# A change to a kernel

A Trainium2 kernel in Tile. Each change is traced through the code before it is run; then its result is given, and at the end why.

## The inputs

From the reference program:

~~~python
D_MODEL = 1024
BATCH = 1
SEQ = 2048
DEPTH = 1
DEC_BATCH = 1
DEC_SEQ = 32
PAST_LEN = 1024
CHUNK = 64
BAND_CHUNKS = 8
ATT_WINDOW = BAND_CHUNKS * CHUNK
A_HEADS = 8
A_HEAD_DIM = D_MODEL // 16
A_WIDTH = A_HEADS * A_HEAD_DIM
REL_MAX = 128
N_REL = (CHUNK - 1) + REL_MAX + 1
B_HEADS = 8
B_HEAD_DIM = D_MODEL // 16
B_WIDTH = B_HEADS * B_HEAD_DIM
B_QKV = 3 * B_WIDTH
CONV_W = 4
GDN_CHUNK = 64
SPLIT_SIZES = (A_WIDTH, A_WIDTH, A_WIDTH, A_WIDTH, B_QKV, B_WIDTH, B_HEADS, B_HEADS, D_MODEL, D_MODEL)
IN_DIM = 4 * A_WIDTH + B_QKV + B_WIDTH + 2 * B_HEADS + 2 * D_MODEL
ALPHA = (2 * DEPTH) ** 0.25
BETA = (8 * DEPTH) ** -0.25
LN_EPS = 1e-5
NORM_EPS = 1e-6
kernel_name = 'hybrid_chunkband_gdn_streaming_step'
~~~

The reference program's inputs, by name, type and shape:

~~~text
x_prompt: float32 [1, 2048, 1024]
x_sample: float32 [1, 32, 1024]
cache_attn_k: float32 [1, 1, 512, 8, 64]
cache_attn_v: float32 [1, 1, 512, 8, 64]
state_conv: float32 [1, 1, 3, 1536]
state_gdn: float32 [1, 1, 8, 64, 64]
ln0_g: float32 [1024]
ln0_b: float32 [1024]
w_in: float32 [1, 1024, 6160]
rel_bias: float32 [1, 8, 192]
conv_w: float32 [1, 4, 1536]
a_log: float32 [1, 8]
dt_bias: float32 [1, 8]
gdn_norm_w: float32 [1, 64]
w_branch_a: float32 [1, 512, 1024]
w_branch_b: float32 [1, 512, 1024]
w_out: float32 [1, 1024, 1024]
ln_g: float32 [1, 1024]
ln_b: float32 [1, 1024]
~~~

## The kernel

This version passes the check below. Parts that the changes do not touch are left out, as marked.

~~~python
import heapq
import math
from collections import deque
from contextlib import ExitStack
import concourse.bass as bass
import concourse.tile as tile
from concourse import mybir
from concourse._compat import with_exitstack
from concourse.masks import make_identity
F32 = mybir.dt.float32
F32R = mybir.dt.float32r
F16 = mybir.dt.float16
# ... lines 13 to 16 left out
PSUM = bass.MemoryType.PSUM
DRAM = bass.MemoryType.DRAM
P = 128
D = 1024
KD = D // P
# ... lines 22 to 24 left out
HALF = SEQ // 2
NH = 8
NP = NH // 2
HD = 64
# ... lines 29 to 66 left out
HS = (slice(0, HD), slice(HD, P))
# ... lines 68 to 70 left out
class Gate:
    def __init__(self, flow, n):
        self.flow, self.free, self.queue = flow, [0.0] * n, deque()
    def ask(self, s):
# ... lines 75 to 77 left out
        else:
            self.queue.append(s)
    def give(self):
# ... lines 81 to 85 left out
        else:
            self.free.append(t)
class Places(Gate):
# ... lines 89 to 94 left out
    def back(self, i):
        self.numbers.append(i)
        self.give()
class Mark:
    def __init__(self, flow):
        self.flow, self.at, self.queue = flow, None, []
    def ask(self, s):
        if self.at is None:
            self.queue.append(s)
# ... lines 104 to 107 left out
        self.at = self.flow.cur.clock
# ... lines 109 to 112 left out
class Queue:
    def __init__(self, flow):
        self.items, self.count = deque(), Gate(flow, 0)
    def put(self, x):
        self.items.append(x)
        self.count.give()
    def get(self):
        yield self.count
        return self.items.popleft()
class Flow:
# ... lines 123 to 128 left out
    def start(self, gen, at=None):
        self.push(Stream(gen, self.cur.clock if at is None else at))
    def run(self, until=None):
        outer = self.cur
        while self.heap and (until is None or until.at is None):
# ... lines 134 to 139 left out
            if what is None:
# ... lines 141 to 148 left out
        assert until is None or until.at is not None, "a stream waits for good"
    def spend(self, key, cost):
# ... lines 151 to 155 left out
        t = max(t, self.busy.get(key, 0.0)) + cost
        self.busy[key] = s.clock = t
        s.last = key
    def transfer(self, queue, size):
        start = max(self.cur.clock + 0.2, self.busy.get(queue, 0.0)) + 0.5
        self.busy[queue] = start
        end = max(start + 0.6, self.busy.get("DMA", 0.0)) + size / 360e3
# ... lines 163 to 166 left out
def width(ap):
    n = 1
    for k in ap.shape[1:]:
        n *= k
    return n
class Engine:
    def __init__(self, flow, eng, key):
        self.flow, self.eng, self.key, self.table = flow, eng, key, False
    def price(self, name, a, k):
        if self.key == "PE":
            n, m = width(a[2]), width(a[1])
            if name == "transpose":
                n = m = max(a[1].shape[0], m)
            if a[1].dtype == F16:
                return max(n / 2400.0, m / 4800.0)
            if a[1].dtype == F32R:
                return n / 2400.0
            return max(n, m) / (1200.0 if name == "transpose" else 600.0)
        ins = [k[x] for x in ("in_", "in0", "in1") if x in k] or list(a[1:2])
        out = k["out"] if "out" in k else a[0]
        n = width(ins[0] if name in ("bn_stats", "tensor_reduce") else out)
        far = any(getattr(x, "space", None) == PSUM for x in ins + [out])
        if self.key == "G":
            if k.get("op") == ALU.pow:
                return 0.55 + 0.125 * n
            return 0.03 + n / 1200.0 if name == "memset" else 0.1 + n / (960.0 if name == "affine_select" else 480.0)
        more = sum(not isinstance(k.get(x, 0.0), (int, float, type(None)))
                   for x in ("scale", "bias", "accum_out", "scalar1", "scalar2"))
        if self.key == "S":
            table = k.get("func") == AF.Ln
            if "func" in k and table != self.table and k["func"] != AF.Copy:
                self.table = table
                return 1.28 + self.price(name, a, k)
            return (0.05 if far else 0.093) + 0.093 * more + n / 1200.0
        fast = name in ("tensor_copy", "tensor_scalar") and not far
        return (0.125 if far else 0.068) + 0.06 * more * fast + n / (1920.0 if fast else 960.0)
    def __getattr__(self, name):
        f = getattr(self.eng, name)
        def call(*a, **k):
            r = f(*a, **k)
            self.flow.spend(self.key, self.price(name, a, k))
            return r
        setattr(self, name, call)
        return call
@with_exitstack
def trunk(ctx: ExitStack, tc: tile.TileContext, x_p, x_s, cache_k, cache_v, st_conv, st_gdn,
          ln0_g, ln0_b, w_in, w_ab, rel_rev, conv_w, a_log, dt_bias, gdn_w, w_a, w_b, w_out,
          ln_g, ln_b, y_p, y_s, nk_p, nv_p, nc_p, ng_p, nk_s, nv_s, nc_s, ng_s):
    nc = tc.nc
    ctx.enter_context(tc.manual_schedule())
    flow = Flow()
    V = Engine(flow, nc.vector, "V")
    S = Engine(flow, nc.scalar, "S")
    G = Engine(flow, nc.gpsimd, "G")
    PE = Engine(flow, nc.tensor, "PE")
    nc.scalar.preload_act_table_set("exp_and_others")
    def dma(dst, src, eng=nc.sync):
        eng.dma_start(dst, src)
        size = 2 if dst.dtype == F16 else 4
        n = size
        for k in dst.shape:
            n *= k
        n = max(n, n // (size * dst.shape[-1]) * 768)
        return flow.transfer("SP" if eng is nc.sync else "S", n)
    def turn(dst, src):
        nc.sync.dma_start_transpose(dst, src)
        n = 2 * P
        for k in dst.shape[1:]:
            n *= k
        flow.busy["SP"] = max(flow.busy.get("SP", 0.0), flow.cur.clock + 0.2) + 0.8
# ... lines 237 to 245 left out
    dram = ctx.enter_context(tc.tile_pool(name="dram", bufs=1, space=DRAM))
# ... lines 247 to 249 left out
    def open_banks(stack, name, **more):
        pool = stack.enter_context(tc.tile_pool(name=name, bufs=1, space=PSUM, reuse_waits="tile"))
        for k, n in more.items():
# ... lines 253 to 262 left out
    kst_dram = [dram.tile([P, 2, BAND], F16, name=f"kst_d{p}") for p in range(NP)]
# ... lines 264 to 273 left out
    state = const.tile([P, NP, HD], F32, name="state")
    state_s = const.tile([P, NP, HD], F32, name="state_s")
# ... lines 276 to 295 left out
        V.tensor_scalar(out=out, in0=ps[:, 0:1], scalar1=1e-24, scalar2=None, op0=ALU.add)
# ... lines 297 to 300 left out
        V.tensor_scalar(out=out.bitcast(I32), in0=out.bitcast(I32), scalar1=0x7F800000, scalar2=None,
                        op0=ALU.bitwise_and)
    def warm(sp):
        ones = sp.tile([P, 512], F16, name="ones")
        V.memset(ones[:], 1.0)
        ps = pt("w")
        while l_ready[0][7].at is None:
            yield flow.cur.clock + 0.45
            t = flow.cur.clock
            n = int(max(t - max(flow.busy.get("PE", 0.0), 0.4), 0.0) / (0.45 if t < 7.0 else 0.25))
            for _ in range(n):
# ... lines 312 to 326 left out
        V.scalar_tensor_tensor(out=top[:, 0], in0=ln0gT[:], scalar=-1.0, in1=ln0gT[:], op0=ALU.mult, op1=ALU.max)
        V.scalar_tensor_tensor(out=top[:, 1], in0=ln0bT[:], scalar=-1.0, in1=ln0bT[:], op0=ALU.mult, op1=ALU.max)
        V.scalar_tensor_tensor(out=top[:, 0], in0=top[:, 0], scalar=D ** 0.5, in1=top[:, 1], op0=ALU.mult, op1=ALU.add)
        V.tensor_tensor(out=top[:, 1], in0=top[:, 0], in1=top[:, 0], op=ALU.mult)
        V.tensor_reduce(out=h_scale[:, 0:1], in_=top[:, 1], axis=AX.X, op=ALU.add)
        yield
        yield from power(h_scale[:, 1:2], h_scale[:, 0:1])
        V.reciprocal(out=h_scale[:, 2:3], in_=h_scale[:, 1:2])
        V.tensor_scalar(out=h_scale[:, 3:4], in0=h_scale[:, 2:3], scalar1=0.5, scalar2=None, op0=ALU.mult)
        V.tensor_scalar(out=ln0gT[:], in0=ln0gT[:], scalar1=h_scale[:, 1:2], scalar2=None, op0=ALU.mult)
        V.tensor_scalar(out=ln0bT[:], in0=ln0bT[:], scalar1=h_scale[:, 1:2], scalar2=None, op0=ALU.mult)
# ... lines 338 to 365 left out
        V.tensor_scalar(out=gnw[:], in0=ps[:, 84:85], scalar1=0.5, scalar2=None, op0=ALU.mult)
# ... lines 367 to 369 left out
        V.tensor_scalar(out=nalog[:], in0=nalog[:], scalar1=-1.0, scalar2=None, op0=ALU.mult)
    def setup2(sp):
# ... lines 372 to 374 left out
        V.tensor_copy(ext[:, 0:512], rr[:, 0:1].to_broadcast([NH, 512]))
        V.tensor_copy(ext[:, 512:703], rr[:, 1:NREL])
        V.tensor_copy(ext[:, 703:768], rr[:, NREL - 1:NREL].to_broadcast([NH, 65]))
        yield
        dma(ext_row[:], ext[:])
    def spread():
        for h in range(NH):
            dma(ext_dram[h][:], ext_row[h:h + 1, :].to_broadcast([P, 768]))
# ... lines 383 to 386 left out
    def rsqrt(out, in_):
        G.tensor_tensor(out=out, in0=in_, in1=mhalf[0:in_.shape[0], 0:in_.shape[1]], op=ALU.pow)
    hT = [None, None]
    scaled = mark()
    h_ready, l_ready = ([[mark() for _ in range(9)] for _ in range(2)] for _ in range(2))
    h_free = [gate(1), gate(1)]
    SPLIT = 512
    def build_h(half, xpool, nx):
# ... lines 395 to 400 left out
        tiles = [(n + P - 1) // P for n in sizes]
        def free(b):
            yield h_free[b]
            w = SPLIT if b == 0 else HALF + DEC - SPLIT
            hT[half][b] = [hpool.tile([P, KD, w], F16, tag=f"{x}{b}", name=f"{x}{half}{b}") for x in ("hi", "lo")]
            freed[b].done()
        def one(b, t, rows):
# ... lines 408 to 417 left out
            V.bn_aggr(out=mv[:rows, gt, :], in_=st[:rows])
# ... lines 419 to 423 left out
            V.tensor_scalar(out=xt[:rows], in0=xt[:rows], scalar1=mv[:rows, gt, 0:1],
                            scalar2=mv[:rows, gt, 1:2], op0=ALU.subtract, op1=ALU.mult)
            yield freed[b]
            hi, lo = hT[half][b]
            todo = [2, 2, 2]
            def part(q):
# ... lines 430 to 438 left out
                todo[0] -= 1
                if not todo[0]:
# ... lines 441 to 461 left out
                todo[1] -= 1
                if not todo[1]:
                    h_ready[half][gt - half * 8].done()
                yield
                (V if q == 0 and half == 1 else G).tensor_tensor(out=lo[:, ks, c0:c0 + rows], in0=m,
                                                                 in1=hv_, op=ALU.subtract)
                t_gate.give()
                yield
                todo[2] -= 1
                if not todo[2]:
# ... lines 472 to 498 left out
    def fetch(jobs):
        for job in jobs:
# ... lines 501 to 503 left out
            raw = raws[place]
            if job.cols < P:
                G.memset(raw[:], 0.0)
                yield
            for c0, part in job.src:
                for k0 in range(0, KD, 4):
                    t = dma(raw[:, k0:k0 + 4, c0:c0 + part.shape[2]], part[:, k0:k0 + 4, :])
            q_raw.put((job, raw, place, t))
# ... lines 512 to 514 left out
        for _ in range(NRAW):
# ... lines 516 to 521 left out
    def load_rows(w, k, to, ready):
# ... lines 523 to 526 left out
        for c in range(2):
            hi, lo = to(c)
            flow.start(split(hi, lo, wr[:, c * 512:(c + 1) * 512], both[c], V if k % 2 else G, t + SLACK, ready(c)))
        yield
    def load_o():
        for g in h_free:
            yield g
        for i in range(2):
            for name, some in zip(("hi", "lo"), wo):
                t = hpool.tile([P, 2, D], F32R, tag=f"{name}{i}", bufs=1, name=f"wo{name}{i}")
                some += [t[:, 0], t[:, 1]]
# ... lines 538 to 545 left out
        V.reciprocal(out=half_, in_=w_scale[:, wid:wid + 1])
        yield
        V.tensor_scalar(out=inv, in0=half_, scalar1=h_scale[:, 2:3], scalar2=None, op0=ALU.mult)
        V.tensor_scalar(out=half_, in0=half_, scalar1=h_scale[:, 3:4], scalar2=None, op0=ALU.mult)
    started = []
    def divide():
        while True:
            job, raw, place, t = yield from q_raw.get()
            if job.own:
                hi, lo = job.own
            else:
                yield w_gate
                hi = wpool.tile([P, KD, P], F16, tag="whi", bufs=2, name="whi")
                lo = wpool.tile([P, KD, P], F16, tag="wlo", bufs=2, name="wlo")
            sc = w_scale[:, job.wid:job.wid + 1]
            yield t + (SLACK if len(started) > 4 else 0.0)
            started.append(job)
            if job.half == 0:
                S.activation(out=hi[:], in_=raw[:], func=AF.Square, accum_out=w_sq[:])
# ... lines 565 to 567 left out
            src, main = raw[:, :, 0:job.cols], hi[:, :, 0:job.cols]
            S.activation(out=src, in_=src, func=AF.Copy, scale=sc)
            for i in range(2):
# ... lines 571 to 574 left out
                for q in range(0, 4, 2):
                    G.tensor_tensor(out=rest_[:, q:q + 2], in0=src[:, 4 * i + q:4 * i + q + 2],
                                    in1=main[:, 4 * i + q:4 * i + q + 2], op=ALU.subtract)
# ... lines 578 to 584 left out
        job.evac, slots = make[0](*job.key[1:])
# ... lines 586 to 592 left out
    def multiply():
        while True:
            some, todo = [], [(0, 0)]
            while todo:
                bi, which = todo.pop(0)
                if which == len(some):
                    some.append((yield from q_w.get()))
                    job = some[which][0]
                    if which == 0:
                        todo = [(b, w) for b in range(len(job.blocks)) for w in range(1 + job.two)][1:]
# ... lines 603 to 605 left out
                job, wh, wl = some[which]
# ... lines 607 to 640 left out
    def split(hi, lo, wr, give, eng, t, m):
# ... lines 642 to 644 left out
        eng.tensor_tensor(out=lo, in0=wr, in1=hi.bitcast(F32), op=ALU.subtract)
# ... lines 646 to 653 left out
    def leave():
        for _ in range(2):
# ... lines 656 to 688 left out
    def phase_b(half):
        stack = ExitStack()
        open_banks(stack, f"psb{half}", x=2, o=2)
        bp = stack.enter_context(tc.tile_pool(name=f"bp{half}", bufs=1, reuse_waits="tile"))
# ... lines 693 to 697 left out
        def hv(t, h):
            return t[h * HD:(h + 1) * HD]
        def bdv(t, h, nch):
            return t[h * HD:(h + 1) * HD, 0:nch, h * HD:(h + 1) * HD]
        def bcast(ap, nch):
            return ap.unsqueeze(2).to_broadcast([ap.shape[0], nch, HD])
        def diag(name, bufs):
            ts = []
            for i in range(bufs):
                t = bp.tile([P, 8, P], F32, name=f"{name}{i}")
                ts.append(t)
            return ts
        zeroed = mark()
        def zeros():
            for t in [t for some in (k_bd, qk_bd, q_bd, kd_bd, u_bd) for t in some]:
                V.memset(t[:], 0.0)
                yield flow.cur.clock + ZERO
            zeroed.done()
        k_bd, qk_bd = (diag(n, NPAR) for n in ("k_bd", "qk_bd"))
        q_bd, kd_bd, u_bd = (diag(n, NSIDE) for n in ("q_bd", "kd_bd", "u_bd"))
        pd = [dram.tile([32, 1024], F32, name=f"sol_p{half}{i}") for i in range(2 * NP)]
        ud = [dram.tile([32, 1024], F32, name=f"sol_u{half}{i}") for i in range(2 * NP)]
        p_cs, v_ts = ([bp.tile([P, 8, HD], F32, name=f"{x}{i}") for i in range(NSIDE)] for x in ("p_c", "v_t"))
        col = bp.tile([P, 2, NP, nch_all], F32, name="col")
        negc = bp.tile([P, NP, nch_all], F32, name="negc")
# ... lines 723 to 725 left out
        def block(p, b):
# ... lines 727 to 729 left out
            k.prep, k.side, k.out = mark(), mark(), mark()
            if p is None:
# ... lines 732 to 745 left out
        if last:
            order.append(sample)
            sample.qk = bp.tile([P, 2, NP * CH], F32, name="qk_s")
            sample.v = bp.tile([P, NP * CH], F32, name="v_s")
            sample.z = bp.tile([P, NP, DEC], F32, name="z_s")
            G.memset(sample.qk[:], 0.0)
            G.memset(sample.v[:], 0.0)
        for n, k in enumerate(order):
# ... lines 754 to 757 left out
        todo, decays, q_sys = Queue(flow), Queue(flow), Queue(flow)
        def job_ab():
            raw = raw_s = None
            def decay(bi, c0, n):
                w = max(n, CH)
                ab = raw[:, c0:c0 + w] if bi < 2 else raw_s[:, 0:w]
                t1 = bp.tile([P, 512], F32, tag="ex", bufs=1, name="row1")[0:NH]
                t2 = bp.tile([P, 8, HD], F32, tag="e_in", bufs=1, name="row2")[0:NH].rearrange("p c i -> p (c i)")
                yield tail_slot
                reset = bp.tile([P, 512], F32, tag="po", bufs=2, name="reset")[0:NH]
                G.memset(reset, 1.0)
                G.memset(chunked(reset)[:, :, 0:1], 0.0)
                if n < w:
                    V.memset(t2[:, n:w], 0.0)
                a = ab[0:NH, 0:n]
                be = ab[32:40, 0:n]
# ... lines 774 to 781 left out
                V.tensor_tensor_scan(out=ab[0:NH, 0:w], data0=reset[:, 0:w], data1=t2[:, 0:w], initial=0.0,
# ... lines 783 to 785 left out
                t = dma(gc_dram[:, half * HALF + c0:half * HALF + c0 + w], ab[0:NH, 0:w])
# ... lines 787 to 789 left out
                for c in range(nb):
                    for h in range(2):
                        PE.matmul(cps[HS[h], c, :], ab[0:40, c * CH:(c + 1) * CH], ident[0:40, 0:40],
# ... lines 793 to 796 left out
                        V.tensor_copy(col[HS[h], qn, :, cb:cb + nb],
                                      cps[HS[h], :, r0 + h:r0 + NH:2].rearrange("p c n -> p n c"))
                bank["b"].give()
                yield
                nv = negc[:, :, cb:cb + nb]
                S.activation(out=nv, in_=col[:, 0, :, cb:cb + nb], func=AF.Exp)
                V.tensor_scalar(out=nv, in0=nv, scalar1=-1.0, scalar2=None, op0=ALU.mult)
                if bi == len(AB_BLOCKS[half]) - 1:
                    yield t
                    decay_done.done()
            def evac(bi, c0, n, gcol, ps):
                nonlocal raw, raw_s
                if bi == 0:
                    raw = bp.tile([P, 32, 32], F32, tag="sys_p", bufs=2, name="ab")[:].rearrange("p j i -> p (j i)")
                    G.memset(raw[0:40, 0:HALF], 0.0)
                    if last:
                        raw_s = bp.tile([P, CH], F32, name="ab_s")
                        V.memset(raw_s[:], 0.0)
                ab = raw[:, c0:c0 + n] if bi < 2 else raw_s[:, 0:n]
                inv = w_inv[:, 48:49]
                S.activation(out=ab[0:40], in_=ps[HD:HD + 40, 0:n], func=AF.Copy, scale=inv[HD:HD + 40])
                yield
                V.scalar_tensor_tensor(out=ab[0:40], in0=ps[0:40, 0:n], scalar=inv[0:40], in1=ab[0:40], op0=ALU.mult,
                                       op1=ALU.add)
                bank["pj"].give()
                yield
                V.tensor_scalar(out=ab[0:NH], in0=ab[0:NH], scalar1=dtb[:], scalar2=None, op0=ALU.add)
                S.activation(out=ab[32:40], in_=ab[32:40], func=AF.Tanh, scale=0.5)
                yield
                decays.put(lambda: decay(bi, c0, n))
            return evac, ()
        def conv(raw, f, n, out):
            acc = bp.tile([P, 512], F32, tag="acc", bufs=1, name="acc")
            S.activation(out=acc[:, 0:n], in_=raw[:, 0:n], func=AF.Copy, scale=cwT[:, f, 0:1])
            yield
            for t in range(1, 4):
                V.scalar_tensor_tensor(out=acc[:, 0:n], in0=raw[:, t:t + n], scalar=cwT[:, f, t:t + 1],
                                       in1=acc[:, 0:n], op0=ALU.mult, op1=ALU.add)
                yield
            e = bp.tile([P, 512], F32, tag="e", bufs=1, name="e")
# ... lines 837 to 840 left out
        def worker(todo):
            while True:
                f = yield from todo.get()
                yield from f()
        def job_conv(p, i):
            f = 4 * i + p
            raw = raw_s = None
            def begin():
                nonlocal raw, raw_s
                raw = bp.tile([P, 3 + HALF], F32, tag="raw", bufs=2, name=f"raw{p}{i}")
                G.tensor_copy(raw[:, 0:3], carry[:, f, :])
                if last:
                    raw_s = bp.tile([P, 3 + DEC], F32, tag="raw_s", bufs=2, name=f"raws{p}{i}")
                    G.tensor_copy(raw_s[:, 0:3], carry_s[:, f, :])
            def finish(b):
                k = blocks[p][b]
                if i == 0:
                    yield qk_slots
                    k.qk = bp.tile([P, 2, 512], F32, tag="qk", bufs=NQK, name=f"qk{p}{b}")
                if i == 2:
                    yield v_slots
                    k.v = bp.tile([P, 512], F32, tag="v", bufs=2, name=f"v{p}{b}")
                yield from conv(raw[:, b * 512:b * 512 + 515], f, 512, k.qk[:, i, :] if i < 2 else k.v[:])
                if i:
                    (k.qk_ready if i == 1 else k.v_ready).done()
                if b == 1:
                    G.tensor_copy(carry[:, f, :], raw[:, HALF:HALF + 3])
                    if last:
                        G.tensor_copy(carry_s[:, f, :], raw_s[:, DEC:DEC + 3])
# ... lines 870 to 874 left out
            def evac(bi, c0, n, gcol, ps):
# ... lines 876 to 879 left out
                S.activation(out=raw[:, 3 + c0:3 + c0 + m], in_=ps[:, 0:m], func=AF.Copy, scale=inv)
# ... lines 881 to 884 left out
                if bi == 0:
                    todo.put(lambda: finish(0))
                elif bi == len(BLOCKS[half]) - 1:
                    todo.put(lambda: finish(1))
# ... lines 889 to 912 left out
        def prep():
            yield decay_done
            for k in order:
                yield e_slot
                nch = k.nch
                n = nch * CH
                gcb = k.gcb = bp.tile([P, 512], F32, tag="gcb", bufs=1, name="gcb")
                g0 = half * HALF
                for h in range(2):
                    if k.p is None:
                        src = gc_dram[:].rearrange("(p h) t -> h p t", h=2)[h:h + 1, :, SEQ:SEQ + CH]
                        t = dma(chunked(gcb[HS[h], 0:n]), src.to_broadcast([HD, NP, CH]))
                    else:
                        c0 = g0 + k.b * 512
                        t = dma(gcb[HS[h], 0:n], gc_dram[2 * k.p + h:2 * k.p + h + 1, c0:c0 + n].to_broadcast([HD, n]))
                yield t
                e_in = k.e_in = bp.tile([P, 8, HD], F32, tag="e_in", bufs=1, name="e_in")
                V.tensor_tensor(out=e_in[:, 0:nch], in0=chunked(gcb[:, 0:n]), in1=bcast(k.gcol, nch), op=ALU.subtract)
                yield
                for h in range(2):
                    for c in range(0, nch, 4):
                        G.affine_select(out=hv(e_in, h)[:, c:c + 4], in_=hv(e_in, h)[:, c:c + 4],
                                        pattern=[[0, 4], [1, HD]], base=0, channel_multiplier=-1,
                                        compare_op=ALU.is_ge, fill=NEG)
                yield
                S.activation(out=e_in[:, 0:nch], in_=e_in[:, 0:nch], func=AF.Exp)
                yield
                k.sc = bp.tile([P, 4, 8], F32, tag="sc", bufs=9, name="sc")
                s_k, s_l = (k.sc[:, i, 0:nch] for i in (2, 3))
                V.tensor_tensor(out=s_k, in0=chunked(gcb[:, 0:n])[:, :, CH - 1], in1=k.gcol, op=ALU.subtract)
                ex = k.ex = bp.tile([P, 512], F32, tag="ex", bufs=1, name="ex")
                S.activation(out=ex[:, 0:n], in_=gcb[:, 0:n], func=AF.Exp)
                S.activation(out=s_k, in_=s_k, func=AF.Exp)
                yield
                V.tensor_copy(s_l, chunked(ex[:, 0:n])[:, :, CH - 1])
                k.prep.done()
        def lengths(k, i, ss, ps, sq):
# ... lines 950 to 952 left out
            for c in range(nch):
                PE.matmul(ps[0:HD, c * 2:c * 2 + 2], sq[:, c, :], sel[:], start=True, stop=True)
            yield
            sv = ps[0:HD, 0:16].rearrange("p (c h) -> p c h", h=2)
# ... lines 957 to 963 left out
        def by_token(src, nch, put):
# ... lines 965 to 970 left out
            for o in range(2):
                for h in range(2):
                    put(o, h, ps[HS[o], 0:m * P].rearrange("p (c a d) -> p c a d", a=2, d=HD)[:, :, h, :])
# ... lines 974 to 977 left out
        def side(k, ss):
            nch = k.nch
            n = nch * CH
            G.tensor_tensor(out=k.sc[:, 0, 0:nch], in0=ss[:, 1, 0:nch], in1=expo[:, 1, 0:nch], op=ALU.pow)
# ... lines 982 to 988 left out
            swap = bp.tile([P, 2, 8], F32, tag="low", bufs=3, name="swap")
# ... lines 990 to 992 left out
            def scale(i, o, h):
                x = k.sc[HS[h], 2 * i, o:nch:2] if o == h else swap[HS[o], i, o:nch:2]
                return x.unsqueeze(2).to_broadcast([HD, nch // 2, HD])
            def put_k(o, h, v):
                V.tensor_tensor(out=k.kdb[HS[h], o:nch:2, HS[h]], in0=v, in1=scale(1, o, h), op=ALU.mult)
            def put_v(o, h, v):
                x = scale(0, o, h)
                if k.p is None:
# ... lines 1001 to 1011 left out
            if k.p is not None:
                qk_slots.give()
            G.tensor_tensor(out=k.rr[:, 0:nch], in0=ss[:, 0, 0:nch], in1=expo[:, 0, 0:nch], op=ALU.pow)
            yield k.v_ready
            yield from by_token(k.v, nch, put_v)
            if k.p is not None:
                v_slots.give()
            k.side.done()
        def local():
            for k in order:
                yield from system(k)
        def system(k):
# ... lines 1024 to 1027 left out
            yield k.prep
# ... lines 1029 to 1036 left out
            ss = bp.tile([P, 2, 8], F32, tag="ss", bufs=9, name="ss")
            k.rr = bp.tile([P, 8], F32, tag="rr", bufs=9, name="rr")
# ... lines 1039 to 1042 left out
            inv = bp.tile([P, 8], F32, tag="inv", bufs=2, name="inv")
# ... lines 1044 to 1048 left out
            e_p = k.gcb[:].rearrange("p (c i) -> p c i", i=HD)
            V.tensor_tensor(out=e_p[:, 0:nch], in0=e_in[:, 0:nch], in1=bcast(s_p, nch), op=ALU.mult)
            yield
            for g0 in range(0, nch, 4):
# ... lines 1053 to 1059 left out
                pv = ps[:, 0:(g1 - g0) * P].rearrange("p (c a d) -> p c a d", a=2, d=HD)
# ... lines 1061 to 1063 left out
                    V.tensor_tensor(out=qkb[HS[h], g0:g1, HS[h]], in0=hv(pv, h)[:, :, 0, :],
                                    in1=hv(e_in, h)[:, g0:g1], op=ALU.mult)
                bank["b"].give()
                yield
            dv = pd[k.n % (2 * NP)][:].rearrange("(c k) (j i) -> k j c i", k=4, i=32)
            for q in range(4):
                b = q % 2
                t = dma(dv[q][:, 0:nch], p_c[q * 32:q * 32 + 32, 0:nch, b * 32:b * 32 + 32])
            q_sys.put((k, t))
            flow.start(side(k, ss))
        def solve():
            while True:
                k, t = yield from q_sys.get()
                sys_p = bp.tile([P, 32, 32], F32, tag="sys_p", bufs=2, name="sys_p")
                sys_u = bp.tile([P, 8, 32], F32, tag="sys_u", bufs=2, name="sys_u")
                sys_t = bp.tile([P, 8, 32], F32, tag="sys_t", bufs=2, name="sys_t")
                G.memset(sys_u[:], 0.0)
                for g in range(4):
                    G.memset(sys_u[g * 32:(g + 1) * 32].rearrange("p r i -> p (r i)")[:, g::36], 1.0)
                yield t
                p0 = pd[k.n % (2 * NP)][:]
                for g in range(4):
                    t = dma(sys_p[g * 32:(g + 1) * 32].rearrange("p j i -> p (j i)"),
                            bass.AP(p0.tensor, p0.offset, [[1024, 32], [1, 1024]]))
                yield t
                yield from substitute(sys_p, sys_u, sys_t)
                for g in range(4):
                    t = dma(ud[k.n % (2 * NP)][:].rearrange("s (r g i) -> g s r i", g=4, i=32)[g], sys_u[g * 32:(g + 1) * 32])
                flow.start(inverse(k, t))
        def substitute(sys_p, sys_u, sys_t):
            for j in range(31):
                nr = j // 4 + 1
                w = 31 - j
                if nr == 1:
                    V.tensor_scalar(out=sys_t[:, 0, 0:w], in0=sys_p[:, j, j + 1:32], scalar1=sys_u[:, 0, j:j + 1],
                                    scalar2=None, op0=ALU.mult)
                else:
                    V.tensor_tensor(out=sys_t[:, 0:nr, 0:w], in0=sys_u[:, 0:nr, j:j + 1].to_broadcast([P, nr, w]),
                                    in1=sys_p[:, j:j + 1, j + 1:32].to_broadcast([P, nr, w]), op=ALU.mult)
                yield
                V.tensor_tensor(out=sys_u[:, 0:nr, j + 1:32], in0=sys_u[:, 0:nr, j + 1:32],
                                in1=sys_t[:, 0:nr, 0:w], op=ALU.subtract)
                yield
        def inverse(k, t):
            k.un = yield from u_slots.take()
            k.ub = u_bd[k.un]
            nch, ub, p_c = k.nch, k.ub, k.p_c
            u0 = ud[k.n % (2 * NP)][:]
            yield t
            tu = bp.tile([P, 8, 32], F32, tag="tu", bufs=1, name="tu")
            t = dma(tu[:, 0:nch], bass.AP(u0.tensor, u0.offset, [[32, P], [4096, nch], [1, 32]]))
            yield t
            tu_t = bp.tile([P, 8, 32], F32, tag="tu_t", bufs=1, name="tu_t")
            V.transpose(out=tu_t[:, 0:nch], in_=tu[:, 0:nch])
            for h in range(2):
                for b in range(2):
                    r0 = h * HD + b * 32
                    S.copy(out=ub[r0:r0 + 32, 0:nch, r0:r0 + 32], in_=tu[r0:r0 + 32, 0:nch])
            yield
            z_c = bp.tile([P, 8, 32], F32, tag="z_c", bufs=1, name="z_c")
            yield bank["b"]
            ps = pt("b")
            for h in range(2):
                r0 = h * HD
                for c in range(nch):
                    PE.matmul(ps[r0 + 32:r0 + 64, c * 32:(c + 1) * 32], p_c[r0:r0 + 32, c, 32:64], tu_t[r0:r0 + 32, c, :],
                              start=True, stop=True)
            yield
            for h in range(2):
                r0 = h * HD + 32
                S.activation(out=z_c[r0:r0 + 32, 0:nch], func=AF.Copy, scale=-1.0,
                             in_=ps[r0:r0 + 32, 0:nch * 32].rearrange("p (c i) -> p c i", i=32))
            yield
            for h in range(2):
                r0 = h * HD + 32
                for c in range(nch):
                    PE.matmul(ps[r0 - 32:r0, 256 + c * 32:256 + (c + 1) * 32], z_c[r0:r0 + 32, c, :],
                              tu[r0:r0 + 32, c, :], start=True, stop=True)
            yield
            for h in range(2):
                r0 = h * HD
                S.copy(out=ub[r0:r0 + 32, 0:nch, r0 + 32:r0 + 64],
                       in_=ps[r0:r0 + 32, 256:256 + nch * 32].rearrange("p (c i) -> p c i", i=32))
            bank["b"].give()
            p_slots.back(k.pn)
            yield k.side
            k.ready.done()
        x_banks = places(2)
        xb, ob_ = ([pt(x) for _ in range(2)] for x in "xo")
        left = [len(order)]
        def outputs(m, x, os_, vc=None, end=None):
            PE.matmul(os_, m, x, start=vc is None, stop=vc is not None)
            yield
            if vc is not None:
# ... lines 1158 to 1160 left out
        def chain(some):
            for k in some:
# ... lines 1163 to 1165 left out
                xs, ys, ds_ = (xb[xn][:, i * HD:(i + 1) * HD] for i in range(3))
                os_ = ob_[xn][:, 0:HD]
                for c in range(k.nch):
                    st = k.state[c]
                    vc = v_t[:, c if k.p is None else c % 4 * 2 + c // 4, :]
                    PE.matmul(xs, k.kb[:, c, :], st, start=True, stop=True)
                    yield
                    r = bp.tile([P, HD], F32, tag=f"r{xn}", bufs=2, name="r")
# ... lines 1174 to 1178 left out
                    vn = bp.tile([P, HD], F32, tag=f"vn{xn}", bufs=2, name="vn")
# ... lines 1180 to 1191 left out
        def tail(k):
# ... lines 1193 to 1195 left out
            sq = bp.tile([P, 512], F32, tag="po", bufs=2, name="sqo")
            S.activation(out=chunked(sq[:, 0:n]), in_=k.v_t[:, 0:nch], func=AF.Square)
            yield
            ms = bp.tile([P, 3, 8], F32, tag="ms", bufs=2, name="ms")
# ... lines 1200 to 1202 left out
            if k.p is not None:
                m1, lens = m1.rearrange("p (j a) -> p a j", a=2), lens.rearrange("p (a j) -> p a j", a=2)
            V.tensor_scalar(out=m1, in0=lens, scalar1=0.5 * HD ** -0.5, scalar2=None, op0=ALU.mult)
# ... lines 1206 to 1211 left out
            V.tensor_scalar(out=m0, in0=m0, scalar1=1.0 / HD, scalar2=NORM_EPS, op0=ALU.mult, op1=ALU.add)
# ... lines 1213 to 1217 left out
            for c in range(0, nch, 2):
                G.tensor_tensor(out=k.v_t[:, c:c + 2], in0=k.v_t[:, c:c + 2], in1=bcast(m2[:, c:c + 2], 2), op=ALU.mult)
# ... lines 1220 to 1222 left out
            if k.p is None:
                gb = bp.tile([P, NP, DEC], F32, tag="gs", bufs=1, name="gs")
# ... lines 1225 to 1237 left out
            else:
                gb = bp.tile([P, 2, 4 * CH], F32, tag="po", bufs=2, name="gb")
# ... lines 1240 to 1247 left out
                gz = bp.tile([P, 1], F32, tag="gz", bufs=2, name="gz")
# ... lines 1249 to 1259 left out
            if k.p is None:
                yield
                for q in range(NP):
                    dma(g_dram[1][q][:, SEQ:T], gb[:, q, :])
            tail_slot.give()
            left[0] -= 1
            if not left[0]:
                done.done()
        def make(p, i):
            if p is None:
                return job_ab()
            return job_conv(p, i) if i < 3 else job_z(p)
        for g in (zeros(), worker(todo), worker(decays), prep(), local(), solve(), solve()):
            flow.start(g)
        for some in blocks + ([[sample]] if last else []):
            flow.start(chain(some))
        return stack, make, done
    def phase_a(half):
        stack = ExitStack()
        open_banks(ctx if half else stack, f"psa{half}", a=3, c=1)
        ap = stack.enter_context(tc.tile_pool(name=f"ap{half}", bufs=1, reuse_waits="tile"))
        last = half == 1
        base = BAND if last else 0
        KW = base + HALF
        done = mark()
# ... lines 1285 to 1288 left out
        parts = [ap.tile([P, 2, 512], F16, name=f"part{i}") for i in range(NPART)]
        part_slots = places(NPART)
        def divide_rows(ps, m, his, los, leave):
# ... lines 1292 to 1294 left out
            for h in range(2):
                V.scalar_tensor_tensor(out=los[h], in0=ps[HS[h], 0:m], scalar=SMALL, in1=his[h],
                                       op0=ALU.mult, op1=ALU.subtract)
# ... lines 1298 to 1301 left out
        for i in range(2):
            t = ap.tile([P, 2, HALF], F16, name=f"ql{i}")
            for h in range(2):
                G.memset(t[HS[1 - h], h], 0.0)
            low_q.append(t)
        pairs = []
        for p in range(NP):
            k = Pair()
            k.p = p
            k.v, k.k, k.q, k.z, k.b = mark(), mark(), mark(), [mark() for _ in BLOCKS[half]], [mark(), mark()]
            k.v_s_done, k.sampled, k.unit_known = mark(), mark(), mark()
            k.tiles = {}
            pairs.append(k)
        def biases():
            for k in pairs:
                k.bias = []
                for h in range(2):
                    yield bias_slots[h]
                    b = ap.tile([P, KEYS], F32, tag=f"bias{h}", bufs=2 - h, name=f"bias{k.p}{h}")
                    k.bias.append(b)
                    e = ext_dram[2 * k.p + h][:]
                    yield dma(b[:], bass.AP(e.tensor, e.offset + 127, [[767, P], [1, KEYS]]))
# ... lines 1324 to 1329 left out
        def rows_out(buf, src, n, dst, p, more=None):
            full, cs = n // P, slice(p * P, (p + 1) * P)
            some = [(t, min(P, n - t)) for t in range(0, n, P)]
            some = [(src[:, t:t + m], m, dst[t:t + m, cs]) for t, m in some]
            if more:
                some.append((more[0], DEC, more[1][:, cs]))
            yield bank["b"]
            ps = pt("b")
            for i, (x, m, _) in enumerate(some):
# ... lines 1339 to 1341 left out
            for i, (x, m, _) in enumerate(some):
# ... lines 1343 to 1348 left out
            for i, (x, m, to) in enumerate(some):
# ... lines 1350 to 1352 left out
        def job_v(k):
            p = k.p
            vf = vt = t0 = None
            def begin():
                nonlocal vf, vt, t0
                vf = ap.tile([P, KW + DEC], F32, tag="vf", bufs=1, name=f"vf{p}")
                k.vt = vt = ap.tile([P, KW // 512, 2, 4, P], F16, tag="vt", bufs=2, name=f"vt{p}")
                t0 = dma(vf[:, 0:BAND], v_dram[p][:]) if last else 0.0
            def rest():
# ... lines 1362 to 1370 left out
                landed = [mark() for _ in range(0, KW // P, 4)]
                for t in range(0, KW // P, 4):
# ... lines 1373 to 1377 left out
                    V.scalar_tensor_tensor(out=both[:, 1], in0=src, scalar=vsc[:], in1=both[:, 0], op0=ALU.mult,
                                           op1=ALU.subtract)
# ... lines 1380 to 1410 left out
        def job_k(k):
            p = k.p
            kst = t0 = None
            def begin():
                nonlocal kst, t0
                k.kst = kst = ap.tile([P, 2, KW], F16, tag="kst", bufs=2, name=f"kst{p}")
                k.k_s = ap.tile([P, DEC], F32, tag="k_s", bufs=2, name=f"ks{p}") if last else None
                t0 = dma(kst[:, :, 0:BAND], kst_dram[p][:]) if last else 0.0
            def evac(bi, c0, n, gcol, ps):
# ... lines 1420 to 1447 left out
                if kr is not None:
# ... lines 1449 to 1452 left out
        def job_q(k):
            p = k.p
            qd = ql = None
            def begin():
# ... lines 1457 to 1459 left out
                V.tensor_scalar(out=u[:, 0:1], in0=u[:, 0:1], scalar1=HD ** -0.5 / SMALL ** 2, scalar2=None, op0=ALU.mult)
# ... lines 1461 to 1463 left out
                V.tensor_scalar(out=u[:, 3:4], in0=u[:, 3:4], scalar1=HD ** -0.5, scalar2=None, op0=ALU.mult)
                k.unit_known.done()
                k.qd = qd = ap.tile([P, 2, HALF], F16, tag="qd", bufs=2, name=f"qd{p}")
# ... lines 1467 to 1519 left out
        pus = [ap.tile([P, 2 * KEYS], F16, name=f"pu{i}") for i in range(NPU)]
        pts = [ap.tile([P, 10, P], F16, name=f"pt{i}") for i in range(NPT)]
# ... lines 1522 to 1551 left out
        def score(h, k, t, w, place, before, turn_):
# ... lines 1553 to 1560 left out
            for i, (s0, sn) in enumerate(pieces):
# ... lines 1562 to 1589 left out
            (G if (t + h) % 2 else V).tensor_tensor(out=both[:, nkc:2 * nkc], in0=sb[:, 0:nkc], in1=both[:, 0:nkc],
                                                    op=ALU.subtract)
# ... lines 1592 to 1597 left out
        def product(h, k, t, gt, w, pu, place, nk, kc, at):
# ... lines 1599 to 1603 left out
            if w.og is None:
# ... lines 1605 to 1610 left out
            for i in range(nk):
                kt = kc // P + i
                oc = w.ps[:, h * HD:(h + 1) * HD]
# ... lines 1614 to 1814 left out
    def last_weights():
        x_t = []
        for _ in range(3):
            yield x_slots
            x_t.append(fp.tile([P, D], F32, tag="xt", bufs=5, name="wr")[:])
# ... lines 1820 to 1887 left out
        for br, some in units:
# ... lines 1889 to 2076 left out
        V.scalar_tensor_tensor(out=xt[:rows], in0=xt[:rows], scalar=mv[:rows, gt, 0:1], in1=rowv["l0g"][:rows],
                               op0=ALU.subtract, op1=ALU.mult)
        yield
        V.scalar_tensor_tensor(out=xt[:rows], in0=xt[:rows], scalar=mv[:rows, gt, 1:2], in1=rowv["l0b"][:rows],
                               op0=ALU.mult, op1=ALU.add)
# ... lines 2082 to 2093 left out
        V.bn_stats(out=w.st[:rows, c, :], in_=xt[:rows, cs])
# ... lines 2095 to 2100 left out
        V.bn_aggr(out=m2[:rows], in_=w.st[:rows])
        V.tensor_scalar(out=m2[:rows, 1:2], in0=m2[:rows, 1:2], scalar1=LN_EPS, scalar2=None, op0=ALU.add)
# ... lines 2103 to 2134 left out
    for half in range(2):
# ... lines 2136 to 2140 left out
        if half:
            wr_pool.append(ctx.enter_context(tc.tile_pool(name="wr0", bufs=1)))
# ... lines 2143 to 2161 left out
    fp = ctx.enter_context(tc.tile_pool(name="fp", bufs=1, reuse_waits="tile"))
# ... lines 2163 to 2168 left out
    for some, more in zip(wo, late_wo):
# ... lines 2170 to 2209 left out
~~~

## The check

Each version is built for the chip and then run in the instruction-level simulator with its race detector on. The run must end, and the outputs must be finite and agree with the reference within bounds. A version can fail by a data race, a semaphore race, a deadlock, NaN or inf, wrong values, a read of memory that it has not written, or a refusal by the build. The simulator fills memory that was never written with NaN and refuses most reads of bytes that still belong to an earlier tile. Tile gives a tile its slot at its first write; tiles of one tag take their slots in the order in which the code first writes them, while other ready work may be reordered; a deadlock over slots is found when the kernel is built.

## Change 1, to the kernel above

~~~diff
--- before.py
+++ after.py
@@ -807,7 +807,7 @@
             def evac(bi, c0, n, gcol, ps):
                 nonlocal raw, raw_s
                 if bi == 0:
-                    raw = bp.tile([P, 32, 32], F32, tag="sys_p", bufs=2, name="ab")[:].rearrange("p j i -> p (j i)")
+                    raw = bp.tile([P, 2, 32, 32], F32, tag="sys_p", bufs=1, name="ab")[:, 0].rearrange("p j i -> p (j i)")
                     G.memset(raw[0:40, 0:HALF], 0.0)
                     if last:
                         raw_s = bp.tile([P, CH], F32, name="ab_s")
@@ -1073,36 +1073,48 @@
             flow.start(side(k, ss))
         def solve():
             while True:
-                k, t = yield from q_sys.get()
-                sys_p = bp.tile([P, 32, 32], F32, tag="sys_p", bufs=2, name="sys_p")
-                sys_u = bp.tile([P, 8, 32], F32, tag="sys_u", bufs=2, name="sys_u")
-                sys_t = bp.tile([P, 8, 32], F32, tag="sys_t", bufs=2, name="sys_t")
-                G.memset(sys_u[:], 0.0)
+                some = [(yield from q_sys.get())]
+                if some[0][0].p is not None:
+                    some.append((yield from q_sys.get()))
+                n = len(some)
+                sys_p = bp.tile([P, 2, 32, 32], F32, tag="sys_p", bufs=1, name="sys_p")
+                sys_u = bp.tile([P, 2, 8, 32], F32, tag="sys_u", bufs=1, name="sys_u")
+                sys_t = bp.tile([P, 2, 8, 32], F32, tag="sys_t", bufs=1, name="sys_t")
+                G.memset(sys_u[:, 0:n], 0.0)
                 for g in range(4):
-                    G.memset(sys_u[g * 32:(g + 1) * 32].rearrange("p r i -> p (r i)")[:, g::36], 1.0)
+                    for b in range(n):
+                        G.memset(sys_u[g * 32:(g + 1) * 32, b].rearrange("p r i -> p (r i)")[:, g::36], 1.0)
+                for _, t in some:
+                    yield t
+                for b, (k, _) in enumerate(some):
+                    p0 = pd[k.n % (2 * NP)][:]
+                    for g in range(4):
+                        t = dma(sys_p[g * 32:(g + 1) * 32, b].rearrange("p j i -> p (j i)"),
+                                bass.AP(p0.tensor, p0.offset, [[1024, 32], [1, 1024]]))
                 yield t
-                p0 = pd[k.n % (2 * NP)][:]
-                for g in range(4):
-                    t = dma(sys_p[g * 32:(g + 1) * 32].rearrange("p j i -> p (j i)"),
-                            bass.AP(p0.tensor, p0.offset, [[1024, 32], [1, 1024]]))
-                yield t
-                yield from substitute(sys_p, sys_u, sys_t)
-                for g in range(4):
-                    t = dma(ud[k.n % (2 * NP)][:].rearrange("s (r g i) -> g s r i", g=4, i=32)[g], sys_u[g * 32:(g + 1) * 32])
-                flow.start(inverse(k, t))
+                yield from substitute(sys_p[:, 0:n], sys_u[:, 0:n], sys_t[:, 0:n])
+                for b, (k, _) in enumerate(some):
+                    for g in range(4):
+                        t = dma(ud[k.n % (2 * NP)][:].rearrange("s (r g i) -> g s r i", g=4, i=32)[g],
+                                sys_u[g * 32:(g + 1) * 32, b])
+                    flow.start(inverse(k, t))
         def substitute(sys_p, sys_u, sys_t):
+            n = sys_p.shape[1]
             for j in range(31):
                 nr = j // 4 + 1
                 w = 31 - j
                 if nr == 1:
-                    V.tensor_scalar(out=sys_t[:, 0, 0:w], in0=sys_p[:, j, j + 1:32], scalar1=sys_u[:, 0, j:j + 1],
-                                    scalar2=None, op0=ALU.mult)
+                    V.tensor_tensor(out=sys_t[:, :, 0, 0:w], in0=sys_u[:, :, 0, j:j + 1].to_broadcast([P, n, w]),
+                                    in1=sys_p[:, :, j, j + 1:32], op=ALU.mult)
+                    yield
+                    V.tensor_tensor(out=sys_u[:, :, 0, j + 1:32], in0=sys_u[:, :, 0, j + 1:32],
+                                    in1=sys_t[:, :, 0, 0:w], op=ALU.subtract)
                 else:
-                    V.tensor_tensor(out=sys_t[:, 0:nr, 0:w], in0=sys_u[:, 0:nr, j:j + 1].to_broadcast([P, nr, w]),
-                                    in1=sys_p[:, j:j + 1, j + 1:32].to_broadcast([P, nr, w]), op=ALU.mult)
-                yield
-                V.tensor_tensor(out=sys_u[:, 0:nr, j + 1:32], in0=sys_u[:, 0:nr, j + 1:32],
-                                in1=sys_t[:, 0:nr, 0:w], op=ALU.subtract)
+                    V.tensor_tensor(out=sys_t[:, :, 0:nr, 0:w], in0=sys_u[:, :, 0:nr, j:j + 1].to_broadcast([P, n, nr, w]),
+                                    in1=sys_p[:, :, j:j + 1, j + 1:32].to_broadcast([P, n, nr, w]), op=ALU.mult)
+                    yield
+                    V.tensor_tensor(out=sys_u[:, :, 0:nr, j + 1:32], in0=sys_u[:, :, 0:nr, j + 1:32],
+                                    in1=sys_t[:, :, 0:nr, 0:w], op=ALU.subtract)
                 yield
         def inverse(k, t):
             k.un = yield from u_slots.take()
@@ -1269,7 +1281,7 @@
             if p is None:
                 return job_ab()
             return job_conv(p, i) if i < 3 else job_z(p)
-        for g in (zeros(), worker(todo), worker(decays), prep(), local(), solve(), solve()):
+        for g in (zeros(), worker(todo), worker(decays), prep(), local(), solve()):
             flow.start(g)
         for some in blocks + ([[sample]] if last else []):
             flow.start(chain(some))
~~~

### Trace

1. Hunks in order.
   - `job_ab`/`evac`: the `ab` tile of tag `sys_p` goes from `[P, 32, 32]`, two slots, to `[P, 2, 32, 32]`, one slot. `raw` is its `[:, 0]` half.
   - `solve`: takes two blocks from `q_sys`, or the sample alone. `sys_p`, `sys_u`, `sys_t` gain a block axis and drop to `bufs=1`. The memsets, loads and stores loop over that axis.
   - `substitute`: both steps run over all blocks with one more free dimension. The `nr == 1` product becomes a `tensor_tensor`.
   - Stream list: one `solve()` instead of two.

2. Space. `sys_p` took 2 x 4096 bytes a partition and now takes 1 x 8192. `sys_u` and `sys_t` took 2 x 1024 each and now take 1 x 2048 each. The pool does not grow.

3. The `ab` view. `[:, 0]` gives `[P, 32, 32]`, and the rearrange gives `[P, 1024]`. `G.memset(raw[0:40, 0:HALF])` uses HALF = 1024, so it ends exactly at the end of half 0. The columns are those used before.

4. Can `sys_p` want its only slot while `ab` is still to be read? Its first write is a load in `solve`, after an item from `q_sys`. Items come from `system`, which has `yield k.prep`; `prep` begins with `yield decay_done`. `decay_done.done()` comes at the end of the decay of the last block, and `worker(decays)` runs decays one after another. Given that blocks evacuate in their order, every read of `ab` is therefore issued before that load. The release needs nothing behind the load.

5. Pairing. `local` does `for k in order: yield from system(k)`, so `q_sys.put((k, t))` follows `order`. There are NP = 4 pairs of heads and two 512-column blocks each: 8 blocks. Trips in half 0 take (0,1), (2,3), (4,5), (6,7). In half 1 `order.append(sample)` is the visible placement of the sample, giving a fifth trip with `p is None` and `n = 1`. No odd block waits for a missing partner. After the last trip the stream rests on `q_sys.get()`, as an endless server does; the mark `done`, set by `tail`, is what ends a half.

6. Does waiting for a partner close a circle over `p_slots`? Block 0 keeps its `p_c` until `p_slots.back(k.pn)` in `inverse`, and block 1 must pass `system` first. There are NSIDE of them. With NSIDE at 2 or more, block 1 gets its own. With 1, block 1 could not start and the pair would never form. The constant's line is left out; `k_bd`, with NPAR tiles, raises the same question. The former pair of solvers could overlap only if at least two `p_c` existed, which suggests 2 without proving it. At 2, trip (2,3) starts after the inverses of 0 and 1, which need their own solve, a `u_slots` place and `bank["b"]`. This remains an unproved point.

7. Does the side work need the solve? `flow.start(side(k, ss))` runs on its own and gives back `qk_slots` and `v_slots` without waiting for `solve`. Block 1's convolution input is therefore not held behind the inverse of block 0 through those gates. Where `side` takes its place in `kd_bd` is left out; two places would serve the first pair.

8. Memsets. For `n = 2`, `sys_u[:, 0:2]` is cleared, then for each b and g the flattened `[32, 256]` view at `g::36` is set. For g = 3 the last index is 3 + 7*36 = 255, the last element. Row 4r+g has its diagonal at 32r + 4r + g = 36r + g, so the unit matrix is right in both halves. Sample: only half 0 is cleared, loaded and read, because the arguments are `[:, 0:n]` with `n = 1`. No unwritten half is read.

9. Loads. Each destination `sys_p[g*32:(g+1)*32, b]` is 32 x 1024, fed by the DRAM pattern `[[1024, 32], [1, 1024]]`. The sample has index 8 by the order shown, hence `pd[0]`; `dv[q][:, 0:nch]` with nch = 4 writes rows 0 to 15, while rows 16 to 31 keep block 0's finite data. Block 0's earlier load precedes this, since five trips are taken in sequence and `p_slots` limits how far `local` can run ahead, provided NSIDE is below 8.

10. Substitution, j = 0: nr = 1, w = 31. Factor `[P, 2, 1]` broadcasts to `[P, 2, 31]`; row `sys_p[:, :, 0, 1:32]` is `[P, 2, 31]`; output matches. The replaced scalar multiply computes the same products, then the subtraction touches columns 1:32.
    Middle, j = 15: nr = 4, w = 16, all operands `[P, 2, 4, 16]`.
    Last, j = 30: nr = 8, w = 1, operands `[P, 2, 8, 1]`, column 31. Row 4r+g is still zero at columns left of its diagonal, so including all four g in a row of r is harmless as before.

11. Are three free dimensions legal for `tensor_tensor`? The Trainium skill names its layout as three 3-D patterns and says elsewhere that partitions are a separate channel count, outside the step/count pairs. `[2, nr, w]` is exactly three. The zero-step broadcasts occupy one of those dimensions. All operands start at partition 0 in SBUF, so the two inputs do not begin in different quadrants.

12. Ordering. The Trainium skill warns that program order on VectorE does not make a dependent read safe. Every new access is a Tile tile or a slice of it, so the product, the subtraction and the next column's factor get their waits from Tile. The `yield t` values only steer issue times. The next trip's `G.memset` waits for release of the previous `sys_u`, whose four stores per block were issued earlier by this one stream.

13. Two inverses start nearly together. Do their one-slot tiles deadlock? `tu`, `tu_t`, `z_c` all have `bufs=1`. The block 1 load into `tu` may be issued before block 0's last matmul reading `tu`. The load then holds the SP queue until that matmul finishes. The remaining work of block 0 is a transpose, copies on ScalarE and matmuls, none needing a new load. The second `V.transpose` follows its own load, and `z_c` follows the first matmuls. A circle would need PE, V or S work issued ahead of block 0's remaining work yet dependent on a later SP transfer. Consumers in this code are issued after a modelled arrival (`yield t`), while the gap between the inverses is four stores, about 2 microseconds. That makes a circle narrow, though it is not excluded, since `bank["b"]` can delay block 0.

14. Stores. `sys_u[g*32:(g+1)*32, b]` is `[32, 8, 32]`, matching `[g]` of the `g s r i` view. Each `inverse(k, t)` receives its own k and its own last store time; generator arguments are bound at the call. `ud` has eight entries, so the pair uses distinct ones.

15. Forecast: the arithmetic, shapes, initialisation and slot sizes hold. The riskiest new access is the one-slot `sys_p` load after `ab`, closed by `yield decay_done`. The residual risk is deadlock, through NSIDE/NPAR or the close inverses of step 13; no printed line forces it. A pass is expected.

Verdict before the run: it passes the check (chance of passing: 75 in 100).

### Result

The version deadlocked.

~~~text
DeadlockException: Deadlock detected!
Tile tu_2400 (needed by I-2401, InstDMACopy from kernel.py::224) is waiting for a slot of tag 'tu' (without tag= or offset=, a tile's tag is its name) of pool 'bp0' (bufs=1); all of that tag's slots are held by tu_2378.
If the tiles on a line above must be live at the same time, raise bufs= for their tag or give some of them another tag.
  line 2216, in kernel: with _tile.TileContext(nc) as tc:
~~~

## Trying a fix

Step 13 names this circle. In `bp0`, `tu_2400` of one `inverse` has its load I-2401 queued while `tu_2378` of the other holds the only slot. A repair must trace the last read of `tu` before the next load. A gate does that without more SBUF.

~~~diff
--- before.py
+++ after.py
@@ -1117,4 +1117,5 @@
                                     in1=sys_t[:, :, 0:nr, 0:w], op=ALU.subtract)
                 yield
+        tu_slot = gate(1)
         def inverse(k, t):
             k.un = yield from u_slots.take()
@@ -1123,4 +1124,5 @@
             u0 = ud[k.n % (2 * NP)][:]
             yield t
+            yield tu_slot
             tu = bp.tile([P, 8, 32], F32, tag="tu", bufs=1, name="tu")
             t = dma(tu[:, 0:nch], bass.AP(u0.tensor, u0.offset, [[32, P], [4096, nch], [1, 32]]))
@@ -1152,4 +1154,5 @@
                     PE.matmul(ps[r0 - 32:r0, 256 + c * 32:256 + (c + 1) * 32], z_c[r0:r0 + 32, c, :],
                               tu[r0:r0 + 32, c, :], start=True, stop=True)
+            tu_slot.give()
             yield
             for h in range(2):
~~~

The gate opens only after the second group of matmuls, the last readers of `tu` and `z_c`; `tu_t` is read earlier. The next load therefore enters the queue behind no untraced reader. The holder already has its `u_slots` place and waits only for `bank["b"]`, so no gate circle is visible. SBUF use is unchanged. The remaining risk is another slot circle, perhaps over `sys_p` or the places whose counts are not printed, that this deadlock hid. Chance of passing: 80 in 100.

The patched version passed the check.

The pass confirms that ordering the two uses of `tu` removes the deadlock; it does not show which work closed the circle, and the patched version was not run on a chip. The patch cures the fault and keeps the paired solve. It gives up issuing the next load early. "A repair must trace the last read" is too strong: a second slot for `tu` could also do, if the pool has room.

## Why change 1 failed

Tile frees a slot only after every accessor of its tile, so under `tc.manual_schedule()` a load into a one-slot tag can block its queue for readers issued later. The message names the exhausted tag. Before the change, as far as the printed lines show, only the spacing between single inverses from two solvers protected these lines; likely another stream's work, waiting for a later transfer, closed the circle.

On a chip. The build stops while the instructions are being ordered, so no program exists and nothing reaches a chip.

The trace in hindsight. Step 13 reached the right place and then discounted it: "the gap between the inverses is four stores, about 2 microseconds. That makes a circle narrow". The gap was not compared with the load's own modelled time. `n = max(n, n // (size * dst.shape[-1]) * 768)` gives 196608 bytes for a store and 786432 for the load. With `size / 360e3`, four stores last about 2.2 µs and the load at least about 3.5 µs. The second load therefore comes before any reader of the first `tu`, unless `u_slots` delays it. Overlap was to be expected, and a delay at `bank["b"]` was not needed for it.

Step 13 also took comfort in the first block needing no new load itself; other work ahead of it on PE, V or S can need one. Step 15 then called the `sys_p` load the riskiest new access, though `decay_done` closes that one and no printed gate closed `tu`.

To carry over. When a change starts two streams together that used to start singly, list every tag with fewer slots than the tiles they may now want at once, whichever queue makes the first write. Compare the modelled gap between the starts with the time until the last reader of the tile that holds the slot is issued, unless a gate orders them. An overlap alone is not a deadlock: it becomes one when something that those readers wait for depends on the blocked write, or is itself queued behind the blocked write or depends on work that is.
